# A change to a kernel

A Trainium2 kernel in Tile for eight cores. Each change is traced through the code before it is run; then its result is given, and at the end why.

## The inputs

From the reference program:

~~~python
D_MODEL = 1024
BATCH = 1
SEQ = 256
DEPTH = 1
MIX_DIM = D_MODEL
HEAD_DIM = 64
ATTN_DIM = MIX_DIM // 2
N_ATTN_HEADS = ATTN_DIM // HEAD_DIM
POOL_DIM = MIX_DIM - ATTN_DIM
POOL_WINDOWS = (2, 4, 8, 16)
N_POOL_GROUPS = len(POOL_WINDOWS)
POOL_GROUP_DIM = POOL_DIM // N_POOL_GROUPS
Q_BLOCK = 128
IN_DIM = POOL_DIM + 3 * ATTN_DIM + N_ATTN_HEADS
N_EXPERT_GROUPS = 4
EXPERTS_PER_GROUP = 8
TOP_K = 2
D_EXPERT = D_MODEL // 2
PLE_DIM = 256
EPS = 1e-6
kernel_name = "hybrid_pool_fox_hmoe_ple"
_drawn_inputs = setup_float32
def setup_float32(seed: int = 0) -> dict:
    key = jax.random.key(0)
    ks = jax.random.split(key, 24)
    L, D, H = DEPTH, D_MODEL, N_ATTN_HEADS
    G, E, F = N_EXPERT_GROUPS, EXPERTS_PER_GROUP, D_EXPERT
    nrm = lambda k, shape, fan_in: jax.random.normal(k, shape, jnp.float32) * (fan_in ** -0.5)
    gain = lambda k, shape: 1.0 + 0.02 * jax.random.normal(k, shape, jnp.float32)
    return {
        "x": jax.random.normal(ks[0], (BATCH, SEQ, D), jnp.float32),
        "p": jax.random.normal(ks[1], (L, BATCH, SEQ, PLE_DIM), jnp.float32),
        "g_mix": gain(ks[2], (L, D)),
        "w_in": nrm(ks[3], (L, D, IN_DIM), D),
        "b_f": jnp.linspace(1.0, 4.0, H, dtype=jnp.float32)[None, :] + 0.1 * jax.random.normal(ks[4], (L, H), jnp.float32),
        "w_pool": nrm(ks[5], (L, N_POOL_GROUPS, POOL_GROUP_DIM, POOL_GROUP_DIM), POOL_GROUP_DIM),
        "s_pool": gain(ks[6], (L, POOL_DIM)),
        "w_out": nrm(ks[7], (L, MIX_DIM, D), MIX_DIM),
        "g_ffn": gain(ks[8], (L, D)),
        "w_grp": nrm(ks[9], (L, D, G), D),
        "b_grp": 0.01 * jax.random.normal(ks[10], (L, G), jnp.float32),
        "w_rt": nrm(ks[11], (L, D, G * E), D),
        "b_rt": 0.01 * jax.random.normal(ks[12], (L, G * E), jnp.float32),
        "w_e_gate": nrm(ks[13], (L, G, E, D, F), D),
        "w_e_up": nrm(ks[14], (L, G, E, D, F), D),
        "w_e_down": nrm(ks[15], (L, G, E, F, D), F),
        "g_ple": gain(ks[16], (L, D)),
        "w_ple_gate": nrm(ks[17], (L, D, D), D),
        "w_ple_proj": nrm(ks[18], (L, PLE_DIM, D), PLE_DIM),
        "g_final": gain(ks[19], (D,)),
    }
def setup_float32(seed=0):
    import zlib
    import numpy as np
    out = dict(_drawn_inputs(seed))
    spreads = {}
    factors = {'s_pool': 2.706,
     'b_grp': 8.0,
     'b_rt': 17.559,
     'g_ple': 64.0,
     'g_final': 8.009,
     'g_ffn': 3.869}
    for name, (base, spread) in spreads.items():
        noise = np.random.default_rng([zlib.crc32(name.encode()), seed]).standard_normal(out[name].shape)
        drawn = base * np.exp(spread * noise) if base else spread * noise
        out[name] = __import__('jax').numpy.asarray(drawn.astype(out[name].dtype))
    for name, factor in factors.items():
        out[name] = (out[name] * factor).astype(out[name].dtype)
    return out
def setup_inputs():
    return {k: jnp.asarray(v).astype(jnp.bfloat16) for k, v in setup_float32(0).items()}
~~~

## The kernel

This version passes the check below. Parts that the changes do not touch are left out, as marked.

~~~python
import numpy as np
import concourse.bass as bass
from concourse import mybir
BF = mybir.dt.bfloat16
F32 = mybir.dt.float32
ALU = mybir.AluOpType
ACT = mybir.ActivationFunctionType
AX = mybir.AxisListType
G = [list(range(8))]
D, S = 1024, 256
KD = 8
NE = 4
CAP = 32
EPS = 1e-6
NEG = -1e30
PAIR = ("core_a", "core_b")
ALL = ("core_a", "core_b", "hbm")
def input_shard_spec():
    return {
        "w_e_gate": (None, PAIR, "hbm", None, None),
        "w_e_up": (None, PAIR, "hbm", None, None),
        "w_e_down": (None, PAIR, "hbm", None, None),
        "w_pool": (None, PAIR, None, "hbm"),
        "s_pool": (None, ALL),
        "b_f": (None, ALL),
        "w_ple_gate": (None, None, ALL),
        "w_ple_proj": (None, None, ALL),
        "g_final": (ALL,),
    }
def place_tables():
    out = np.zeros((8, 128, S), np.float32)
    for c in range(8):
        for q in range(128):
            out[c, q, 128 * (q // 16 % 2) + 16 * c + q % 16] = 1.0
    return out
def kernel(tc, ins, outs):
    nc = tc.nc
    V, A, T, P, Q = nc.vector, nc.scalar, nc.tensor, nc.gpsimd, nc.sync
    wtab = nc.inline_tensor(np.repeat(np.array([2, 2, 4, 4, 8, 8, 16, 16], np.float32), 128).reshape(8, 128), name="window_table")
    places = nc.inline_tensor(place_tables().astype(mybir.dt.np(BF)), name="place_tables")
    pid = nc.sync.partition_id()
    with (
        tc.sbuf_pool(name="big", bufs=1) as big,
        tc.sbuf_pool(name="sb", bufs=1) as sb,
        tc.psum_pool(name="ps", bufs=1) as ps,
    ):
        def pa(shape, dt=F32, name="pa"):
            return ps.tile(shape, dt, tag="A", bufs=2, name=name)
        def pb(shape, dt=F32, name="pb"):
            return ps.tile(shape, dt, tag="B", bufs=2, name=name)
        def pc(shape, dt=F32, name="pc"):
            return ps.tile(shape, dt, tag="C", bufs=4, name=name)
        x0 = sb.tile([128, 2, D], BF, name="x0", tag="s1")
        xap = ins["x"][0]
        for a in range(2):
            Q.dma_start(out=x0[:, a, :], in_=xap[a * 128 : (a + 1) * 128, :])
        g8 = sb.tile([8, 128], BF, name="g8")
        A.dma_start(out=g8[:], in_=ins["g_mix"][0].rearrange("(k p) -> k p", p=128))
        g8f = sb.tile([8, 128], BF, name="g8f")
        A.dma_start(out=g8f[:], in_=ins["g_ffn"][0].rearrange("(k p) -> k p", p=128))
        wr_b = sb.tile([128, KD, 36], BF, name="wr_b")
        A.dma_start(out=wr_b[:, :, 4:36], in_=ins["w_rt"][0].rearrange("(k p) c -> p k c", p=128))
        win = big.tile([128, KD, 336], BF, name="win")
        wsrc = ins["w_in"][0].rearrange("(k p) c -> p k c", p=128)
        pg = nc.sync.snap(pid // 2)
        for i in range(2):
            Q.dma_start(out=win[:, :, 64 * i : 64 * i + 64], in_=wsrc[:, :, bass.ds(pid * 64 + 512 * (i + 1), 64)])
        Q.dma_start(out=win[:, :, 128:129], in_=wsrc[:, :, bass.ds(pid + 2048, 1)])
        bf_b = sb.tile([128, 1], BF, name="bf_b")
        Q.dma_start(out=bf_b[:], in_=ins["b_f"][0:1, :].broadcast_to([128, 1]))
        Q.dma_start(out=win[:, :, 144:272], in_=wsrc[:, :, bass.ds(pg * 128, 128)])
        Q.dma_start(out=win[:, :, 272:336], in_=wsrc[:, :, bass.ds(pid * 64 + 1536, 64)])
        win_w = sb.tile([128, 1], F32, name="win_w")
        Q.dma_start(out=win_w[:], in_=wtab[bass.ds(pid, 1), :].rearrange("o p -> p o"))
        wpool_b = sb.tile([128, 64], BF, name="wpool_b")
        Q.dma_start(out=wpool_b[:], in_=ins["w_pool"][0, 0])
        sp_b = sb.tile([64, 1], BF, name="sp_b")
        Q.dma_start(out=sp_b[:], in_=ins["s_pool"][0].rearrange("(p o) -> p o", o=1))
        wout = big.tile([128, D], BF, name="wout")
        Q.dma_start(out=wout[0:64, :], in_=ins["w_out"][0, bass.ds(pid * 64, 64), :])
        Q.dma_start(out=wout[64:128, :], in_=ins["w_out"][0, bass.ds(pid * 64 + 512, 64), :])
        big_dmas = []
        def load(out, in_):
            d = Q.dma_start(out=out, in_=in_)
            if len(big_dmas) >= 4:
                tc.add_manual_dep(d.ins, big_dmas[-4].ins.name,
                                  mybir.DependencyInfo(mybir.DependencyClass.Sync, mybir.DependencyReason.DATA),
                                  reason="pace the weight stream")
            big_dmas.append(d)
        g4 = sb.tile([4, 256], BF, name="g4")
        br_b = sb.tile([1, 36], BF, name="br_b")
        pin = sb.tile([128, 2, 256], BF, name="pin")
        g8p = sb.tile([8, 128], BF, name="g8p")
        gfin = sb.tile([128, 128], BF, name="gfin")
        place = sb.tile([128, S], BF, name="place")
        xo = sb.tile([32, D], BF, name="xo")
        small = [
            (wr_b[:, :, 0:4], ins["w_grp"][0].rearrange("(k p) c -> p k c", p=128)),
            (g4[:], ins["g_ffn"][0].rearrange("(j f) -> j f", j=4)),
            (xo[0:16, :], xap[bass.ds(pid * 16, 16), :]),
            (xo[16:32, :], xap[bass.ds(pid * 16 + 128, 16), :]),
            (br_b[:, 0:4], ins["b_grp"][0:1, :]),
            (br_b[:, 4:36], ins["b_rt"][0:1, :]),
            (g8p[:], ins["g_ple"][0].rearrange("(j q) -> j q", j=8)),
            (gfin[:], ins["g_final"].rearrange("(o q) -> o q", o=1).broadcast_to([128, 128])),
            (place[:], places[bass.ds(pid, 1), :, :].rearrange("o p t -> (o p) t")),
        ]
        wg = big.tile([128, NE, KD, 512], BF, name="wg")
        wu = big.tile([128, NE, KD, 512], BF, name="wu")
        wd = big.tile([128, NE, 4, D], BF, name="wd")
        for w, n in ((wg, "w_e_gate"), (wu, "w_e_up")):
            for h in range(4):
                for e in range(NE):
                    load(w[:, e, h * 2 : h * 2 + 2, :],
                         ins[n][0, 0, e].rearrange("(k p) f -> p k f", p=128)[:, h * 2 : h * 2 + 2, :])
                    if small:
                        o, i_ = small.pop(0)
                        Q.dma_start(out=o, in_=i_)
        for j in range(4):
            for e in range(NE):
                load(wd[:, e, :, j * 256 : (j + 1) * 256],
                     ins["w_e_down"][0, 0, e].rearrange("(k p) f -> p k f", p=128)[:, :, j * 256 : (j + 1) * 256])
        wpg = big.tile([128, 8, 128], BF, name="wpg")
        wpp = big.tile([128, 2, 128], BF, name="wpp")
        load(pin[:], ins["p"][0, 0].rearrange("(a p) f -> p a f", p=128))
        load(wpp[:], ins["w_ple_proj"][0].rearrange("(k p) q -> p k q", p=128))
        for j in range(8):
            Q.dma_start(out=wpg[16 * j : 16 * j + 16, :, :],
                        in_=ins["w_ple_gate"][0, 128 * j : 128 * j + 128, :].rearrange("(r i) q -> i r q", r=8))
        with tc.manual_schedule(engines={mybir.EngineType.PE, mybir.EngineType.Activation, mybir.EngineType.DVE}):
            diff = sb.tile([128, 128], F32, name="diff")
            P.iota(diff[:], pattern=[[1, 128]], base=0, channel_multiplier=-1, allow_small_or_imprecise_dtypes=True)
            half = sb.tile([128, 2], F32, name="half")
            P.memset(half[:], -0.5)
            uinc = sb.tile([128, 256], F32, name="uinc")
            P.memset(uinc[:, 128:256], 1.0)
            onesb = sb.tile([128, 128], BF, name="onesb")
            P.memset(onesb[:], 1.0)
            scv = sb.tile([128, 1], F32, name="scv")
            P.memset(scv[:], 1.0)
            e4a = sb.tile([4, 128], F32, name="e4a")
            P.iota(e4a[:], pattern=[[1, 128]], base=0, channel_multiplier=-32, allow_small_or_imprecise_dtypes=True)
            tpos = sb.tile([128, 128], F32, name="tpos")
            P.iota(tpos[:], pattern=[[1, 128]], base=1, channel_multiplier=0, allow_small_or_imprecise_dtypes=True)
            slot2 = sb.tile([128, 128], F32, name="slot2")
            P.iota(slot2[:], pattern=[[1, 128]], base=CAP - 1000, channel_multiplier=0, allow_small_or_imprecise_dtypes=True)
            slot = sb.tile([128, CAP], F32, name="slot")
            P.iota(slot[:], pattern=[[1, CAP]], base=-1000, channel_multiplier=0, allow_small_or_imprecise_dtypes=True)
            dblk = sb.tile([128, 128], F32, name="dblk")
            for b in range(4):
                P.iota(dblk[32 * b : 32 * b + 32, :], pattern=[[0, 4], [1, 32]], base=0, channel_multiplier=-1,
                       allow_small_or_imprecise_dtypes=True)
            lg = sb.tile([32, 8], F32, name="lg")
            P.memset(lg[:], NEG)
            key = sb.tile([32, 8], F32, name="key")
            P.memset(key[:], 3e38)
            key2 = sb.tile([32, 8], F32, name="key2")
            P.memset(key2[:], 3e38)
            idb = sb.tile([128, 128], BF, name="idb")
            V.tensor_scalar(idb[:], diff[:], 0.0, None, ALU.is_equal)
            id8 = sb.tile([128, 128], BF, name="id8")
            V.tensor_scalar(id8[:], diff[:], 0.0, 0.125, ALU.is_equal, ALU.mult)
            id32 = sb.tile([128, 128], F32, name="id32")
            V.tensor_scalar(id32[:], diff[:], 0.0, None, ALU.is_equal)
            V.tensor_scalar(uinc[:, 0:128], diff[:], 0.0, None, ALU.is_ge)
            ustr = sb.tile([128, 128], BF, name="ustr")
            V.tensor_scalar(ustr[:], diff[:], 0.0, None, ALU.is_gt)
            mneg = sb.tile([128, 128], BF, name="mneg")
            V.tensor_scalar(mneg[:], diff[:], 0.0, NEG, ALU.is_gt, ALU.mult)
            blk = sb.tile([128, 128], F32, name="blk")
            V.tensor_scalar(blk[:], dblk[:], 0.0, None, ALU.is_equal)
            wide = sb.tile([128, 240], BF, name="wide")
            P.memset(wide[:], 0.0)
            with nc.allow_low_precision("the sum of one-hot rows is exact"):
                V.tensor_reduce(wide[:, 112:128], idb[:].rearrange("p (r i) -> p i r", i=16), AX.X, ALU.add)
            e4b = sb.tile([4, 128], F32, name="e4b")
            V.tensor_scalar(e4b[:], e4a[:], 32.0, None, ALU.is_lt)
            e4 = sb.tile([4, 128], BF, name="e4")
            V.scalar_tensor_tensor(e4[:], e4a[:], 0.0, e4b[:], ALU.is_ge, ALU.mult)
            def rstd(src, n, name, mul=1.0):
                v_ = sb.tile([128, n], F32, name=name + "_v")
                V.tensor_scalar(v_[:], src, mul / D, EPS * mul, ALU.mult, ALU.add)
                r_ = sb.tile([128, n], F32, name=name + "_r")
                P.tensor_tensor(r_[:], v_[:], half[:, 0:n], ALU.pow)
                return r_
            def heat(n, pool=pa):
                warm = pool([128, 128], name="warm")
                for _ in range(n):
                    T.matmul(warm[:], idb[:], id8[:], start=True, stop=True)
            def heat4(n):
                warm = pc([128, 512], name="warm")
                for _ in range(n):
                    T.matmul(warm[:], idb[:], wout[:, 0:512], start=True, stop=True)
            heat(10, pb)
            gps = pa([128, 8], BF, "gps")
            T.transpose(gps[:], g8[:], idb[0:8, 0:8])
            gT = sb.tile([128, 8], F32, name="gT")
            V.tensor_copy(gT[:], gps[:])
            gpf = pa([128, 8], BF, "gpf")
            T.transpose(gpf[:], g8f[:], idb[0:8, 0:8])
            gfT = sb.tile([128, 8], F32, name="gfT")
            V.tensor_copy(gfT[:], gpf[:])
            gw = sb.tile([128, KD, 36], F32, name="gw")
            ghl = sb.tile([128, KD, 2, 36], BF, name="ghl")
            P.tensor_tensor(gw[:], wr_b[:], gfT[:].rearrange("p (k o) -> p k o", o=1).broadcast_to([128, KD, 36]), ALU.mult)
            P.tensor_copy(ghl[:, :, 0, :], gw[:])
            P.tensor_tensor(ghl[:, :, 1, :], gw[:], ghl[:, :, 0, :], ALU.subtract)
            ss0 = sb.tile([128, 2], F32, name="ss0")
            junk = sb.tile([128, D], BF, name="junk")
            xts = [pc([128, 2, 256], BF, "xt") for q in range(4)]
            for a in range(2):
                A.activation(junk[:], x0[:, a, :], ACT.Square, accum_out=ss0[:, a : a + 1])
                for k in range(KD):
                    T.transpose(xts[k // 2][:, k % 2, a * 128 : a * 128 + 128], x0[:, a, k * 128 : k * 128 + 128], idb[:])
            heat(6, pb)
            xh = sb.tile([128, KD, 256], BF, name="xh", tag="s3")
            xl = sb.tile([128, KD, 256], BF, name="xl", tag="s4")
            z = sb.tile([128, 2, 336], F32, name="z")
            zqs = [pa([128, 144], name="zq") for a in range(2)]
            korder = (0, 2, 4, 6, 1, 3, 5, 7)
            def zmm(zt, a, k, src, c0, c1):
                T.matmul(zt[:, 0 : c1 - c0], src[:, k, a * 128 : a * 128 + 128], win[:, k, c0:c1],
                         start=(src is xh and k == 0), stop=(src is xl and k == KD - 1))
            for i, k in enumerate(korder):
                xt = xts[k // 2][:, k % 2, :]
                A.activation(xh[:, k, :], xt, ACT.Copy, scale=gT[:, k : k + 1])
                V.scalar_tensor_tensor(xl[:, k, :], xt, gT[:, k : k + 1], xh[:, k, :], ALU.mult, ALU.subtract)
                if i == 1:
                    rs0 = rstd(ss0[:], 2, "n0")
            for i in range(KD + 1):
                for a in range(2):
                    if i < KD:
                        zmm(zqs[a], a, korder[i], xh, 0, 129)
                for a in range(2):
                    if i > 0:
                        zmm(zqs[a], a, korder[i - 1], xl, 0, 129)
            bf32 = sb.tile([128, 1], F32, name="bf32")
# ... lines 238 to 247 left out
            fl = sb.tile([128, 2], F32, name="fl")
            V.tensor_scalar(fl[:], z[:, :, 128], bf32[:], None, ALU.add)
            nab = sb.tile([128, 2], F32, name="nab")
            V.scalar_tensor_tensor(nab[:], fl[:], -1.0, fl[:], ALU.mult, ALU.min)
            A.activation(nab[:], nab[:], ACT.Softplus)
            qT = sb.tile([64, 256], F32, name="qT")
            kT = sb.tile([64, 256], F32, name="kT")
            A.mul(qT[:], qk[:, 0, :], 0.125)
            V.tensor_copy(kT[:], qk[:, 1, :])
            nlf = sb.tile([128, 2], F32, name="nlf")
            V.scalar_tensor_tensor(nlf[:], fl[:], 0.0, nab[:], ALU.min, ALU.subtract)
            nlb = sb.tile([128, 2, 128], F32, name="nlb")
# ... lines 260 to 263 left out
            mx = sb.tile([128, 2], F32, name="mx")
            sm = sb.tile([128, 2], F32, name="sm")
            rsm = sb.tile([128, 2], F32, name="rsm")
            pr = sb.tile([128, 2, 256], F32, name="pr", tag="s5")
            prn = sb.tile([128, 2, 256], F32, name="prn", tag="s6")
            sps = [pa([128, 256], name="sp") for a in range(2)]
            def scores(a):
                n = 128 * (a + 1)
                sp = sps[a]
                T.matmul(sp[:, 0:n], qT[:, a * 128 : a * 128 + 128], kT[:, 0:n], start=True, stop=False)
                T.matmul(sp[:, 0:n], nlb[:, 0, :], uinc[:, 0:n], start=False, stop=False)
                if a == 1:
                    T.matmul(sp[:, 128:256], nlb[:, 1, :], uinc[:, 0:128], start=False, stop=False)
                T.matmul(sp[:, n - 128 : n], idb[:], mneg[:], start=False, stop=True)
            def soft(a):
                n = 128 * (a + 1)
                V.tensor_reduce(mx[:, a : a + 1], sps[a][:, 0:n], AX.X, ALU.max, negate=True)
                A.activation(pr[:, a, 0:n], sps[a][:, 0:n], ACT.Exp, bias=mx[:, a : a + 1], accum_out=sm[:, a : a + 1])
            def norm(a):
                n = 128 * (a + 1)
                V.reciprocal(rsm[:, a : a + 1], sm[:, a : a + 1])
                V.tensor_scalar(prn[:, a, 0:n], pr[:, a, 0:n], rsm[:, a : a + 1], None, ALU.mult)
# ... lines 286 to 288 left out
            mtab = sb.tile([128, 3, 128], F32, name="mtab")
            band = sb.tile([128, 2, 128], F32, name="band")
            rcnt = sb.tile([128, 128], F32, name="rcnt")
            rwin = sb.tile([128, 1], F32, name="rwin")
            V.tensor_scalar(band[:, 0, :], diff[:], win_w[:], None, ALU.is_lt)
            V.tensor_scalar(band[:, 1, :], diff[:], 128.0, win_w[:], ALU.add, ALU.is_lt)
            V.tensor_scalar(rcnt[:], tpos[:], win_w[:], None, ALU.min)
            V.reciprocal(rcnt[:], rcnt[:])
# ... lines 297 to 309 left out
            norm(1)
            wpool = sb.tile([128, 64], F32, name="wpool")
            V.tensor_copy(wpool[:], wpool_b[:])
            V.tensor_copy(scv[0:64, :], sp_b[:])
            wop = pa([128, KD, 128], BF, "wop")
            for k in range(KD):
                T.transpose(wop[:, k, :], wout[:, k * 128 : k * 128 + 128], idb[:])
            woT = sb.tile([128, KD, 128], BF, name="woT")
            A.copy(woT[:], wop[:])
            ops = []
            for a in range(2):
                for h in range(2):
                    op = pc([128, 512], name="op")
                    T.matmul(op[:], id8[:], x0[:, a, 512 * h : 512 * h + 512], start=True, stop=False)
                    ops.append(op)
            dp = pb([128, 256], name="dp")
            T.matmul(dp[:, 0:128], z[:, 0, 144:272], mtab[:, 0, :], start=True, stop=True)
            T.matmul(dp[:, 128:256], z[:, 0, 144:272], mtab[:, 1, :], start=True, stop=False)
            pt = pa([128, 3, 128], name="pt")
            T.transpose(pt[:, 0, :], prn[:, 0, 0:128], id32[:])
            T.matmul(dp[:, 128:256], z[:, 1, 144:272], mtab[:, 2, :], start=False, stop=True)
            dT = sb.tile([128, 256], F32, name="dT")
            V.tensor_copy(dT[:], dp[:])
            T.transpose(pt[:, 1, :], prn[:, 1, 0:128], id32[:])
            T.transpose(pt[:, 2, :], prn[:, 1, 128:256], id32[:])
            Mp = pa([128, 2, 36], name="Mp")
            for k in range(KD):
                T.matmul(Mp[:], woT[:, k, :], ghl[:, k, :, :], start=(k == 0), stop=(k == KD - 1))
            prT = sb.tile([128, 3, 128], F32, name="prT")
            A.copy(prT[:], pt[:])
            mxs = [pb([128, 128], name="mixp") for a in range(2)]
            for a in range(2):
                T.matmul(mxs[a][0:64, :], wpool[:], dT[:, a * 128 : a * 128 + 128], start=True, stop=True)
# ... lines 343 to 345 left out
            M0 = sb.tile([128, 36], F32, name="M0")
            V.tensor_copy(M0[:], Mp[:, 0, :])
            M1 = sb.tile([128, 36], F32, name="M1")
            V.tensor_tensor(M1[:], M0[:], Mp[:, 1, :], ALU.add)
            Mh = sb.tile([128, 36], BF, name="Mh")
            V.tensor_copy(Mh[:], M1[:])
            Ml = sb.tile([128, 36], BF, name="Ml")
            V.tensor_tensor(Ml[:], M1[:], Mh[:], ALU.subtract)
            mh = sb.tile([128, 256], BF, name="mh")
            ml = sb.tile([128, 256], BF, name="ml")
            for a in range(2):
                c = slice(a * 128, a * 128 + 128)
                A.activation(mh[:, c], mxs[a][:], ACT.Copy, scale=scv[:])
                V.scalar_tensor_tensor(ml[:, c], mxs[a][:], scv[:], mh[:, c], ALU.mult, ALU.subtract)
            parts = [sb.tile([128, D], BF, name="part%d" % a, tag="s2%d" % a) for a in range(2)]
            for a in range(2):
                for h in range(2):
                    T.matmul(ops[2 * a + h][:], mh[:, a * 128 : a * 128 + 128], wout[:, 512 * h : 512 * h + 512], start=False, stop=True)
                A.copy(parts[a][:, 0:512], ops[2 * a][:])
                V.tensor_copy(parts[a][:, 512:1024], ops[2 * a + 1][:])
            plp = pa([128, 2, 36], name="plp")
            for a in range(2):
                c = slice(a * 128, a * 128 + 128)
# ... lines 369 to 371 left out
            pl = sb.tile([128, 2, 36], F32, name="pl")
            A.copy(pl[:], plp[:])
            recs = [sb.tile([128, 4, 256], BF, name="rec%d" % a, tag="r%d" % a) for a in range(2)]
            plr = sb.tile([32, 9, 36], F32, name="plr")
            with tc.collective(replica_groups=G, shared_outs=[recs[0][:], recs[1][:], plr[:, 0:8, :]], sems=3) as cc:
                incs = [cc.remote_dma_broadcast_einops(recs[a][:].rearrange("p j f -> p (j f)"), parts[a][:], remote_sem=cc.sems[a],
                                                       rearrange="R (S p) f -> S (R p) f") for a in range(2)]
                i2 = cc.remote_dma_broadcast_einops(plr[:, 0:8, :], pl[:], remote_sem=cc.sems[2], rearrange="R (S p) a e -> S (a p) R e")
                for a in range(2):
                    cc.wait_inc(cc.sems[a], incs[a], acquire=[recs[a][:]])
                cc.wait_inc(cc.sems[2], i2, acquire=[plr[:, 0:8, :]])
            xop = pb([128, KD, 32], BF, "xop")
            for k in range(KD):
                T.transpose(xop[:, k, :], xo[:, k * 128 : k * 128 + 128], idb[0:32, 0:32])
            xoT = sb.tile([128, KD, 32], BF, name="xoT")
            V.tensor_copy(xoT[:], xop[:])
            xlp = pb([32, 36], name="xlp")
            for k in range(KD):
                for i in range(2):
                    T.matmul(xlp[:], xoT[:, k, :], ghl[:, k, i, :], start=(k == 0 and i == 0), stop=(k == KD - 1 and i == 1))
            A.copy(plr[:, 8, :], xlp[:])
            heat4(0)
            gain = sb.tile([128, 256], F32, name="gain")
            gps2 = pb([128, 256], name="gps2")
            T.matmul(gps2[:], e4[:], g4[:], start=True, stop=True)
            A.copy(gain[:], gps2[:])
            gpl = sb.tile([128, 1], F32, name="gpl")
            gqp = pb([128, 8], BF, "gqp")
            T.transpose(gqp[:], g8p[:], idb[0:8, 0:8])
            ownp = pa([128, 16], BF, "ownp")
            T.transpose(ownp[:], place[0:16, 0:128], idb[0:16, 0:16])
            gq = sb.tile([128, 8], F32, name="gq")
            V.tensor_copy(gq[:], gqp[:])
            gx = sb.tile([128, 8, 16], F32, name="gx")
            V.tensor_tensor(gx[:], ownp[:].rearrange("p (o i) -> p o i", o=1).broadcast_to([128, 8, 16]),
                            gq[:].rearrange("p (j o) -> p j o", o=1).broadcast_to([128, 8, 16]), ALU.mult)
            glp = pa([128, 1], name="glp")
            T.matmul(glp[:], gx[:].rearrange("p j i -> p (j i)"), uinc[:, 255:256], start=True, stop=True)
            V.tensor_scalar(gpl[:], glp[:], 16.0, None, ALU.mult)
            brp = pb([32, 36], name="brp")
            T.matmul(brp[:], onesb[0:1, 0:32], br_b[:], start=True, stop=True)
            br = sb.tile([32, 36], F32, name="br")
            V.tensor_copy(br[:], brp[:])
            lsum = sb.tile([32, 36], F32, name="lsum")
            V.tensor_reduce(lsum[:], plr[:].rearrange("p r e -> p e r"), AX.X, ALU.add)
            h1a = pa([128, 256], name="h1a")
            h1b = pb([128, 256], name="h1b")
            for a in range(2):
                for dst in (h1b, h1a):
# ... lines 421 to 424 left out
            s1 = sb.tile([128, 1], F32, name="s1_")
# ... lines 426 to 428 left out
            hg = sb.tile([128, 256], F32, name="hg")
            V.tensor_tensor(hg[:], h1a[:], gain[:], ALU.mult)
            rs1 = rstd(ssb[:], 1, "n1")
            m1b = sb.tile([128, 256], BF, name="m1b")
            A.activation(m1b[:], hg[:], ACT.Copy, scale=rs1[:])
            le = sb.tile([32, 32], F32, name="le")
            V.scalar_tensor_tensor(lg[:, 0:4], lsum[:, 0:4], rs1[0:32, :], br[:, 0:4], ALU.mult, ALU.add)
            V.scalar_tensor_tensor(le[:], lsum[:, 4:36], rs1[0:32, :], br[:, 4:36], ALU.mult, ALU.add)
            top = sb.tile([32, 8], F32, name="top")
            V.max(top[:], lg[:])
            V.tensor_copy(key[:, 0:1], top[:, 0:1])
            lgr = sb.tile([32, 8], F32, name="lgr")
            V.match_replace(lgr[:], key[:], lg[:], -3e38)
            pen = sb.tile([32, 4], F32, name="pen")
            V.tensor_scalar(pen[:], lgr[:, 0:4], -2e38, NEG, ALU.is_gt, ALU.mult)
            ngm = sb.tile([32, 1], F32, name="ngm")
            V.tensor_scalar(ngm[:], top[:, 0:1], -1.0, None, ALU.mult)
            ge = sb.tile([32, 4], F32, name="ge")
            gs = sb.tile([32, 1], F32, name="gs")
            A.activation(ge[:], lg[:, 0:4], ACT.Exp, bias=ngm[:], accum_out=gs[:])
            lm = sb.tile([32, 4, 8], F32, name="lm")
# ... lines 450 to 452 left out
            top2 = sb.tile([32, 8], F32, name="top2")
            V.max(top2[:], lmf)
            V.tensor_copy(key2[:, 0:2], top2[:, 0:2])
            lmr = sb.tile([32, 32], F32, name="lmr")
            V.match_replace(lmr[:], key2[:], lmf, -3e38)
            selm = sb.tile([32, 32], F32, name="selm")
            V.tensor_scalar(selm[:], lmr[:], -2e38, None, ALU.is_lt)
            nv1 = sb.tile([32, 1], F32, name="nv1")
            V.tensor_scalar(nv1[:], top2[:, 0:1], -1.0, None, ALU.mult)
            ee = sb.tile([32, 32], F32, name="ee")
            A.activation(ee[:], lmf, ACT.Exp, bias=nv1[:])
            e2 = sb.tile([32, 1], F32, name="e2")
            A.activation(e2[:], top2[:, 1:2], ACT.Exp, bias=nv1[:])
            den = sb.tile([32, 1], F32, name="den")
            V.scalar_tensor_tensor(den[:], e2[:], 1.0, gs[:], ALU.add, ALU.mult)
            rden = sb.tile([32, 1], F32, name="rden")
            V.reciprocal(rden[:], den[:])
            comb = sb.tile([32, 32], F32, name="comb")
            V.scalar_tensor_tensor(comb[:], ee[:], rden[:], selm[:], ALU.mult, ALU.mult)
            h1h = sb.tile([128, 256], BF, name="h1h")
            h1l = sb.tile([128, 256], BF, name="h1l")
            A.copy(h1h[:], h1b[:])
            V.tensor_tensor(h1l[:], h1a[:], h1h[:], ALU.subtract)
            mn = sb.tile([128, 8, 256], BF, name="mn", tag="s4")
            cb = sb.tile([128, 2, NE], F32, name="cb")
# ... lines 478 to 482 left out
            mask = sb.tile([128, 2, NE], BF, name="mask")
            V.tensor_scalar(mask[:], cb[:], 0.0, None, ALU.is_gt)
            base = [sb.tile([128, 2, 2, 256], F32, name="base%d" % h, tag="s2%d" % h) for h in range(2)]
# ... lines 486 to 502 left out
            pos = sb.tile([128, 2 * NE], F32, name="pos")
            V.scalar_tensor_tensor(pos[:], mask[:].rearrange("p a e -> p (a e)"), -1000.0,
                                   posp[:].rearrange("p a e -> p (a e)"), ALU.mult, ALU.add)
            sel = sb.tile([128, 2, 128], BF, name="sel")
# ... lines 507 to 510 left out
            cnt = sb.tile([1, 1], mybir.dt.int32, name="cnt")
            V.tensor_reduce(cnt[:], cntp[:], AX.X, ALU.max)
            pw = sb.tile([128, 2, 128], BF, name="pw")
# ... lines 514 to 518 left out
            xg = sb.tile([128, KD, 128], BF, name="xg", tag="s3")
# ... lines 520 to 533 left out
            pwT = sb.tile([128, 2, 128], BF, name="pwT")
# ... lines 535 to 538 left out
            with tc.If(most > CAP, preferred_fallthrough_block=True):
                xg2 = sb.tile([128, KD, 128], BF, name="xg2", tag="r0")
                fb = sb.tile([128, 2048], BF, name="fb", tag="r1")
                sg2 = sb.tile([128, 512], F32, name="sg2", tag="s5")
                ys2 = sb.tile([128, D], BF, name="ys2", tag="s6")
# ... lines 544 to 591 left out
            sg = sb.tile([128, 512], F32, name="sg", tag="s5")
            act = sb.tile([128, 512], BF, name="act")
            for dst, w in ((gt, wg), (up, wu)):
                for k in range(KD):
                    for e in range(NE):
                        r = slice(32 * e, 32 * e + 32)
                        T.matmul(dst[r, :], xg[:, k, r], w[:, e, k, :], start=(k == 0), stop=(k == KD - 1))
            A.activation(sg[:], gt[:], ACT.Silu)
            atp = pa([128, 4, 128], BF, "atp")
            aT = sb.tile([128, 4, 128], BF, name="aT")
            for h in range(2):
                V.tensor_tensor(act[:, h * 256 : h * 256 + 256], sg[:, h * 256 : h * 256 + 256], up[:, h * 256 : h * 256 + 256], ALU.mult)
                for f in (2 * h, 2 * h + 1):
                    T.transpose(atp[:, f, :], act[:, f * 128 : f * 128 + 128], idb[:])
                A.copy(aT[:, 2 * h : 2 * h + 2, :], atp[:, 2 * h : 2 * h + 2, :])
            ysl = sb.tile([128, 4, 256], BF, name="ysl", tag="s6")
            ysb = sb.tile([128, 4, 2, 256], BF, name="ysb", tag="s1")
            yrec = [sb.tile([128, 2, 256], BF, name="yrec%d" % j) for j in range(4)]
            def down(j):
                yp = pb([128, 256], name="yp")
                for f in range(4):
                    for e in range(NE):
                        r = slice(32 * e, 32 * e + 32)
                        T.matmul(yp[r, :], aT[:, f, r], wd[:, e, f, j * 256 : (j + 1) * 256], start=(f == 0), stop=(f == 3))
                A.copy(ysl[:, j, :], yp[:])
            def scat(j):
                for b in range(2):
                    sc = pc([128, 256], name="sc")
                    c = slice(b * 128, b * 128 + 128)
                    T.matmul(sc[:], ysl[:, j, c], pwT[:].rearrange("p a t -> p (a t)"), start=True, stop=True)
                    V.tensor_tensor(ysb[:, j, b, :], sc[:], base[j // 2][:, j % 2, b, :], ALU.add)
            down(0)
            down(1)
# ... lines 625 to 631 left out
            with tc.collective(replica_groups=G, shared_outs=[t[:] for t in yrec], sems=4) as cc:
                incs = [cc.remote_dma_broadcast_einops(yrec[j][:], ysb[:, j, :, :], remote_sem=cc.sems[j],
                                                       rearrange="R (S i) b t -> S (R i) b t") for j in range(4)]
                for j in range(4):
                    cc.wait_inc(cc.sems[j], incs[j], acquire=[yrec[j][:]])
            ysum = pa([128, 256], name="ysum")
            ysu2 = pc([128, 256], name="ysu2")
            for js in (range(6), range(6, 8)):
                for dst in (ysum, ysu2):
                    for jj in js:
                        T.matmul(dst[:], wide[:, 112 - 16 * jj : 240 - 16 * jj], yrec[jj // 2][:, jj % 2, :],
                                 start=(jj == 0), stop=(jj == 7))
            m2 = sb.tile([128, 256], BF, name="m2")
            V.tensor_scalar(m2[:], ysum[:], gpl[:], None, ALU.mult)
            sq = sb.tile([128, 256], BF, name="sq")
            A.activation(sq[:], ysu2[:], ACT.Square)
            h2 = sb.tile([128, 256], F32, name="h2")
            A.copy(h2[:], ysu2[:])
            heat4(2)
            ssp = pb([128, 2], name="ssp")
            for a in range(2):
                T.matmul(ssp[:, a : a + 1], sq[:, a * 128 : a * 128 + 128], onesb[:, 0:1], start=True, stop=True)
            sso = sb.tile([128, 2], F32, name="sso")
            V.tensor_copy(sso[:], ssp[:])
            ptp = pa([128, 2, 2, 128], BF, "ptp")
            for a in range(2):
                for k in range(2):
                    T.transpose(ptp[:, k, a, :], pin[:, a, k * 128 : k * 128 + 128], idb[:])
            pT = sb.tile([128, 2, 256], BF, name="pT")
            V.tensor_copy(pT[:], ptp[:].rearrange("p k a t -> p k (a t)"))
            pj = pb([128, 2, 128], name="pj")
            for a in range(2):
                for k in range(2):
                    T.matmul(pj[:, a, :], pT[:, k, a * 128 : a * 128 + 128], wpp[:, k, :], start=(k == 0), stop=(k == 1))
            heat4(3)
            proj = sb.tile([128, 2, 128], F32, name="proj")
            V.tensor_scalar(proj[:], pj[:], 0.5, None, ALU.mult)
            m2T = sb.tile([128, 8, 256], BF, name="m2T")
            ssr = sb.tile([128, 9, 2], F32, name="ssr")
            P.memset(ssr[:, 8, :], D * EPS)
            resT = sb.tile([128, 256], F32, name="resT")
            with tc.collective(replica_groups=G, shared_outs=[m2T[:], ssr[:, 0:8, :], resT[:]], sems=3) as cc:
                i1 = cc.remote_dma_broadcast_einops(m2T[:], m2[:], remote_sem=cc.sems[0], repeat="R p t -> S p R t")
                i2 = cc.remote_dma_broadcast_einops(ssr[:, 0:8, :], sso[:], remote_sem=cc.sems[1], repeat="R p a -> S p R a")
                i3 = cc.remote_dma_broadcast_einops(resT[:], h2[:], remote_sem=cc.sems[2], rearrange="R (S i) t -> S (R i) t")
# ... lines 677 to 679 left out
            gtp = [pc([128, 128], name="gtp") for a in range(2)]
            rsp = pa([128, 2, 128], name="rsp")
            for a in range(2):
                for r in range(8):
                    T.matmul(gtp[a][:], m2T[:, r, a * 128 : a * 128 + 128], wpg[:, r, :], start=(r == 0), stop=(r == 7))
                if a == 0:
                    for c in range(2):
                        T.transpose(rsp[:, c, :], resT[:, c * 128 : c * 128 + 128], id32[:])
            sst = sb.tile([128, 2], F32, name="sst")
            V.tensor_reduce(sst[:], ssr[:].rearrange("p r a -> p a r"), AX.X, ALU.add)
            rs2 = sb.tile([128, 2], F32, name="rs2")
            P.tensor_tensor(rs2[:], sst[:], half[:], ALU.pow)
            hp = sb.tile([128, 2, 128], F32, name="hp")
            V.tensor_tensor(hp[:], rsp[:], proj[:], ALU.add)
            th = sb.tile([128, 2, 128], F32, name="th")
            gv = sb.tile([128, 2, 128], F32, name="gv")
            h3 = sb.tile([128, 2, 128], F32, name="h3")
            og = sb.tile([128, 2, 128], BF, name="og")
            s3 = sb.tile([128, 2], F32, name="s3_")
            for a in range(2):
                A.activation(th[:, a, :], gtp[a][:], ACT.Tanh, scale=rs2[:, a : a + 1])
            for a in range(2):
                V.tensor_tensor(gv[:, a, :], th[:, a, :], proj[:, a, :], ALU.mult)
            for a in range(2):
                V.tensor_tensor(h3[:, a, :], gv[:, a, :], hp[:, a, :], ALU.add)
                A.activation(junk[:, a * 128 : a * 128 + 128], h3[:, a, :], ACT.Square, accum_out=s3[:, a : a + 1])
            for a in range(2):
                V.scalar_tensor_tensor(og[:, a, :], h3[:, a, :], 32.0, gfin[:], ALU.mult, ALU.mult)
            of = sb.tile([128, 8, 2, 128], BF, name="of")
            s3r = sb.tile([128, 9, 2], F32, name="s3r")
            P.memset(s3r[:, 8, :], D * EPS)
# ... lines 711 to 716 left out
            s3t = sb.tile([128, 2], F32, name="s3t")
            V.tensor_reduce(s3t[:], s3r[:].rearrange("p r a -> p a r"), AX.X, ALU.add)
            rs3 = sb.tile([128, 2], F32, name="rs3")
            P.tensor_tensor(rs3[:], s3t[:], half[:], ALU.pow)
            ob = sb.tile([128, 2, 8, 128], BF, name="ob")
# ... lines 722 to 728 left out
~~~

## The check

Each version is built for the chip and then run in the instruction-level simulator with its race detector on. The run must end, and the outputs must be finite and agree with the reference within bounds. A version can fail by a data race, a semaphore race, a deadlock, NaN or inf, wrong values, a read of memory that it has not written, or a refusal by the build. The simulator fills memory that was never written with NaN and refuses most reads of bytes that still belong to an earlier tile. Tile gives a tile its slot at its first write; tiles of one tag take their slots in the order in which the code first writes them, while other ready work may be reordered; a deadlock over slots is found when the kernel is built.

## Change 1, to the kernel above

~~~diff
--- before.py
+++ after.py
@@ -27,17 +27,14 @@
         "w_ple_proj": (None, None, ALL),
         "g_final": (ALL,),
     }
-def place_tables():
-    out = np.zeros((8, 128, S), np.float32)
-    for c in range(8):
-        for q in range(128):
-            out[c, q, 128 * (q // 16 % 2) + 16 * c + q % 16] = 1.0
-    return out
+def own_tokens():
+    q = np.arange(128)
+    return np.stack([128 * (q // 16 % 2) + 16 * c + q % 16 for c in range(8)]).astype(np.float32)
 def kernel(tc, ins, outs):
     nc = tc.nc
     V, A, T, P, Q = nc.vector, nc.scalar, nc.tensor, nc.gpsimd, nc.sync
     wtab = nc.inline_tensor(np.repeat(np.array([2, 2, 4, 4, 8, 8, 16, 16], np.float32), 128).reshape(8, 128), name="window_table")
-    places = nc.inline_tensor(place_tables().astype(mybir.dt.np(BF)), name="place_tables")
+    otab = nc.inline_tensor(own_tokens(), name="own_tokens")
     pid = nc.sync.partition_id()
     with (
         tc.sbuf_pool(name="big", bufs=1) as big,
@@ -56,10 +53,12 @@
             Q.dma_start(out=x0[:, a, :], in_=xap[a * 128 : (a + 1) * 128, :])
         g8 = sb.tile([8, 128], BF, name="g8")
         A.dma_start(out=g8[:], in_=ins["g_mix"][0].rearrange("(k p) -> k p", p=128))
-        g8f = sb.tile([8, 128], BF, name="g8f")
-        A.dma_start(out=g8f[:], in_=ins["g_ffn"][0].rearrange("(k p) -> k p", p=128))
-        wr_b = sb.tile([128, KD, 36], BF, name="wr_b")
-        A.dma_start(out=wr_b[:, :, 4:36], in_=ins["w_rt"][0].rearrange("(k p) c -> p k c", p=128))
+        gfb = sb.tile([128, KD], BF, name="gfb")
+        A.dma_start(out=gfb[:], in_=ins["g_ffn"][0].rearrange("(p k) -> p k", k=KD))
+        wrt = sb.tile([128, KD, 32], BF, name="wrt")
+        A.dma_start(out=wrt[:], in_=ins["w_rt"][0].rearrange("(p k) c -> p k c", k=KD))
+        wgr = sb.tile([128, KD, 4], BF, name="wgr")
+        A.dma_start(out=wgr[:], in_=ins["w_grp"][0].rearrange("(p k) c -> p k c", k=KD))
         win = big.tile([128, KD, 336], BF, name="win")
         wsrc = ins["w_in"][0].rearrange("(k p) c -> p k c", p=128)
         pg = nc.sync.snap(pid // 2)
@@ -91,19 +90,18 @@
         br_b = sb.tile([1, 36], BF, name="br_b")
         pin = sb.tile([128, 2, 256], BF, name="pin")
         g8p = sb.tile([8, 128], BF, name="g8p")
-        gfin = sb.tile([128, 128], BF, name="gfin")
-        place = sb.tile([128, S], BF, name="place")
+        gf1 = sb.tile([1, 128], BF, name="gf1")
+        otok = sb.tile([128, 1], F32, name="otok")
         xo = sb.tile([32, D], BF, name="xo")
         small = [
-            (wr_b[:, :, 0:4], ins["w_grp"][0].rearrange("(k p) c -> p k c", p=128)),
             (g4[:], ins["g_ffn"][0].rearrange("(j f) -> j f", j=4)),
             (xo[0:16, :], xap[bass.ds(pid * 16, 16), :]),
             (xo[16:32, :], xap[bass.ds(pid * 16 + 128, 16), :]),
             (br_b[:, 0:4], ins["b_grp"][0:1, :]),
             (br_b[:, 4:36], ins["b_rt"][0:1, :]),
             (g8p[:], ins["g_ple"][0].rearrange("(j q) -> j q", j=8)),
-            (gfin[:], ins["g_final"].rearrange("(o q) -> o q", o=1).broadcast_to([128, 128])),
-            (place[:], places[bass.ds(pid, 1), :, :].rearrange("o p t -> (o p) t")),
+            (gf1[:], ins["g_final"].rearrange("(o q) -> o q", o=1)),
+            (otok[:], otab[bass.ds(pid, 1), :].rearrange("o p -> p o")),
         ]
         wg = big.tile([128, NE, KD, 512], BF, name="wg")
         wu = big.tile([128, NE, KD, 512], BF, name="wu")
@@ -146,6 +144,9 @@
             P.iota(slot2[:], pattern=[[1, 128]], base=CAP - 1000, channel_multiplier=0, allow_small_or_imprecise_dtypes=True)
             slot = sb.tile([128, CAP], F32, name="slot")
             P.iota(slot[:], pattern=[[1, CAP]], base=-1000, channel_multiplier=0, allow_small_or_imprecise_dtypes=True)
+            itok = sb.tile([128, S], F32, name="itok", tag="s5")
+            P.iota(itok[:], pattern=[[1, S]], base=0, channel_multiplier=0, allow_small_or_imprecise_dtypes=True)
+            place = sb.tile([128, S], BF, name="place")
             dblk = sb.tile([128, 128], F32, name="dblk")
             for b in range(4):
                 P.iota(dblk[32 * b : 32 * b + 32, :], pattern=[[0, 4], [1, 32]], base=0, channel_multiplier=-1,
@@ -196,13 +197,11 @@
             T.transpose(gps[:], g8[:], idb[0:8, 0:8])
             gT = sb.tile([128, 8], F32, name="gT")
             V.tensor_copy(gT[:], gps[:])
-            gpf = pa([128, 8], BF, "gpf")
-            T.transpose(gpf[:], g8f[:], idb[0:8, 0:8])
-            gfT = sb.tile([128, 8], F32, name="gfT")
-            V.tensor_copy(gfT[:], gpf[:])
             gw = sb.tile([128, KD, 36], F32, name="gw")
             ghl = sb.tile([128, KD, 2, 36], BF, name="ghl")
-            P.tensor_tensor(gw[:], wr_b[:], gfT[:].rearrange("p (k o) -> p k o", o=1).broadcast_to([128, KD, 36]), ALU.mult)
+            gfk = gfb[:].rearrange("p (k o) -> p k o", o=1)
+            P.tensor_tensor(gw[:, :, 0:4], wgr[:], gfk.broadcast_to([128, KD, 4]), ALU.mult)
+            P.tensor_tensor(gw[:, :, 4:36], wrt[:], gfk.broadcast_to([128, KD, 32]), ALU.mult)
             P.tensor_copy(ghl[:, :, 0, :], gw[:])
             P.tensor_tensor(ghl[:, :, 1, :], gw[:], ghl[:, :, 0, :], ALU.subtract)
             ss0 = sb.tile([128, 2], F32, name="ss0")
@@ -313,7 +312,7 @@
             V.tensor_copy(scv[0:64, :], sp_b[:])
             wop = pa([128, KD, 128], BF, "wop")
             for k in range(KD):
-                T.transpose(wop[:, k, :], wout[:, k * 128 : k * 128 + 128], idb[:])
+                T.transpose(wop[:, k, :], wout[:].rearrange("p (q k) -> p k q", k=KD)[:, k, :], idb[:])
             woT = sb.tile([128, KD, 128], BF, name="woT")
             A.copy(woT[:], wop[:])
             ops = []
@@ -382,7 +381,7 @@
                 cc.wait_inc(cc.sems[2], i2, acquire=[plr[:, 0:8, :]])
             xop = pb([128, KD, 32], BF, "xop")
             for k in range(KD):
-                T.transpose(xop[:, k, :], xo[:, k * 128 : k * 128 + 128], idb[0:32, 0:32])
+                T.transpose(xop[:, k, :], xo[:].rearrange("p (q k) -> p k q", k=KD)[:, k, :], idb[0:32, 0:32])
             xoT = sb.tile([128, KD, 32], BF, name="xoT")
             V.tensor_copy(xoT[:], xop[:])
             xlp = pb([32, 36], name="xlp")
@@ -395,6 +394,11 @@
             gps2 = pb([128, 256], name="gps2")
             T.matmul(gps2[:], e4[:], g4[:], start=True, stop=True)
             A.copy(gain[:], gps2[:])
+            V.tensor_scalar(place[:], itok[:], otok[:], None, ALU.is_equal)
+            gfin = sb.tile([128, 128], BF, name="gfin")
+            gfp = pb([128, 128], name="gfp")
+            T.matmul(gfp[:], onesb[0:1, :], gf1[:], start=True, stop=True)
+            A.copy(gfin[:], gfp[:])
             gpl = sb.tile([128, 1], F32, name="gpl")
             gqp = pb([128, 8], BF, "gqp")
             T.transpose(gqp[:], g8p[:], idb[0:8, 0:8])
@@ -642,7 +646,8 @@
                         T.matmul(dst[:], wide[:, 112 - 16 * jj : 240 - 16 * jj], yrec[jj // 2][:, jj % 2, :],
                                  start=(jj == 0), stop=(jj == 7))
             m2 = sb.tile([128, 256], BF, name="m2")
-            V.tensor_scalar(m2[:], ysum[:], gpl[:], None, ALU.mult)
+            V.tensor_scalar(m2[:, 0:128], ysum[:, 0:128], gpl[:], None, ALU.mult)
+            A.activation(m2[:, 128:256], ysu2[:, 128:256], ACT.Copy, scale=gpl[:])
             sq = sb.tile([128, 256], BF, name="sq")
             A.activation(sq[:], ysu2[:], ACT.Square)
             h2 = sb.tile([128, 256], F32, name="h2")
@@ -689,8 +694,6 @@
             V.tensor_reduce(sst[:], ssr[:].rearrange("p r a -> p a r"), AX.X, ALU.add)
             rs2 = sb.tile([128, 2], F32, name="rs2")
             P.tensor_tensor(rs2[:], sst[:], half[:], ALU.pow)
-            hp = sb.tile([128, 2, 128], F32, name="hp")
-            V.tensor_tensor(hp[:], rsp[:], proj[:], ALU.add)
             th = sb.tile([128, 2, 128], F32, name="th")
             gv = sb.tile([128, 2, 128], F32, name="gv")
             h3 = sb.tile([128, 2, 128], F32, name="h3")
@@ -699,9 +702,9 @@
             for a in range(2):
                 A.activation(th[:, a, :], gtp[a][:], ACT.Tanh, scale=rs2[:, a : a + 1])
             for a in range(2):
-                V.tensor_tensor(gv[:, a, :], th[:, a, :], proj[:, a, :], ALU.mult)
-            for a in range(2):
-                V.tensor_tensor(h3[:, a, :], gv[:, a, :], hp[:, a, :], ALU.add)
+                V.scalar_tensor_tensor(gv[:, a, :], th[:, a, :], 1.0, proj[:, a, :], ALU.add, ALU.mult)
+            for a in range(2):
+                V.tensor_tensor(h3[:, a, :], gv[:, a, :], rsp[:, a, :], ALU.add)
                 A.activation(junk[:, a * 128 : a * 128 + 128], h3[:, a, :], ACT.Square, accum_out=s3[:, a : a + 1])
             for a in range(2):
                 V.scalar_tensor_tensor(og[:, a, :], h3[:, a, :], 32.0, gfin[:], ALU.mult, ALU.mult)
~~~

### Trace

**Step 1. The hunks in order.**
- `place_tables` becomes `own_tokens`, an [8,128] fp32 table `otab` in DRAM.
- `g8f` and `wr_b` become `gfb` [128,8], `wrt` [128,8,32] and `wgr` [128,8,4], loaded on the Activation queue with `d = 8p + k`.
- `gfin` and `place` leave the DMA list. `gf1` [1,128] and `otok` [128,1] enter it, and the `w_grp` entry goes.
- `itok` [128,256] fp32, tag `"s5"`, is written by a Pool iota. `place` stays an untagged SBUF tile, now declared after it.
- `gpf` and `gfT` go, and `gw` is built by two Pool multiplies.
- The transposes for `wop` and `xop` read columns `8q + k`.
- DVE builds `place` from `itok` and `otok` after the `gain` copy. `gfin` comes from a K=1 matmul into `gfp`, tag B.
- `m2` is split between DVE and ACT.
- `hp` goes, `gv` gains +1, and `h3` adds `rsp` straight from PSUM.

**Step 2. Own-token table.** For core c and partition q the old table had a 1 at column `128 * (q // 16 % 2) + 16 * c + q % 16`. The new table holds that column number. At c=0, q=0 it is 0; at c=3, q=17 it is 128+48+1 = 177; at c=7, q=127 it is 128+112+15 = 255. `itok` holds 0..255 along the free dimension, and `is_equal` against the per-partition `otok` gives the same one-hot rows. Every number is exact in fp32, and 0/1 is exact in bf16. `otok` arrives by the same access shape as `win_w`: [1,128] rearranged to [128,1]. The values agree.

**Step 3. The re-indexed contraction.** Could `ghl` and its partners use different row orders? `wrt` and `wgr` are `"(p k) c -> p k c"` with k=8, so partition p, index k is row 8p+k. `gfb` is `"(p k) -> p k"`, the same. `woT[:, k, :]` is the transpose of `wout` columns `"p (q k) -> p k q"` at k, so its partition q is column 8q+k. `xoT` matches. For k=0 the rows are 0, 8, ..., 1016; for k=3 they are 3, 11, ..., 1019; for k=7 they are 7, 15, ..., 1023. Together they cover 1024 rows once. The stepped source is a later dimension within its partition's row (step 8 elements, last column 1023), so it stays in the tile. The transposes' outputs remain unit-step in `wop[:, k, :]` and `xop[:, k, :]`, so the 2-byte pairing rule of the Trainium skill's PSUM page is met. The order is consistent.

**Step 4. The Pool multiplies.** `gw[:, :, 0:4]` and `gw[:, :, 4:36]` together write all 36 columns before `P.tensor_copy(ghl[:, :, 0, :], gw[:])`. All operands are SBUF. The broadcast of `gfk` has shapes [128,8,4] and [128,8,32], equal to the other inputs. No printed line still names `gfT`, `g8f` or `wr_b`; the left-out lines cannot be checked for them.

**Step 5. The lifetime of `itok`.** Tag `"s5"` lies in pool `sb`, `bufs=1`: one slot. The printed tiles with that tag, in the order of first writing, are `itok`, `pr`, `sg2` (inside the `If`) and `sg`.
- First write of `itok`: `P.iota(itok[:], ...)` in the constants block.
- Only printed read of `itok`: `V.tensor_scalar(place[:], itok[:], otok[:], None, ALU.is_equal)`, after `A.copy(gain[:], gps2[:])`.
- First write of `pr`: `A.activation(pr[:, a, 0:n], sps[a][:, 0:n], ACT.Exp, ...)` in `soft`.
- Reads of `pr`: `V.tensor_scalar(prn[:, a, 0:n], pr[:, a, 0:n], rsm[...], ...)` in `norm`.

Does the read of `itok` come before `pr` needs the slot? `norm(1)` is a printed call, just before `wpool` is built. The `place` line stands after the first collective, the `xlp` matmuls and the `gain` copy, far below `norm(1)`. So `itok` is still live when `pr` must be written.

**Step 6. Can any order let `itok` finish first?** The block is `tc.manual_schedule(engines={PE, Activation, DVE})`, so DVE keeps the code's order: `norm(1)` before the `place` comparison. The chain is:
1. `pr`'s first write on ACT needs slot s5, which `itok` holds until all its accessors are done.
2. `itok`'s last accessor is the `place` comparison on DVE.
3. DVE reaches that line only after `norm(1)`.
4. `norm(1)` reads `pr[:, 1, :]`, and also `sm[:, 1:2]`, both written by the ACT instruction of `soft(1)`.
5. That ACT instruction needs `pr` to have its slot, back to 1.

The calls of `soft` are in left-out lines, but `norm(1)` needs their result wherever they stand, and it is printed above the comparison. The cycle therefore does not rest on an unseen line. A second path closes it too: `T.transpose(pt[:, 0, :], prn[:, 0, 0:128], id32[:])` precedes the `xlp` and `gps2` matmuls on PE.

**Step 7. Could the slot be something other than shared?** `pr` is [128,2,256] fp32, 2048 bytes per partition, and `itok` is 1024 bytes. The slot is sized to the largest, and `bufs=1` is not overridden in `sb.tile(..., tag="s5")`. With the order of first writing fixed as written, `pr` cannot take s5 ahead of `itok`: the iota stands earlier. Were `pr` first, `itok` would wait for `pr`'s last read; the code does not write it so. One slot and two overlapping lives remain, and that cycle over slots is visible at build time.

**Step 8. `gfp` in tag B.** The sequence around it is `xop`, `xlp`, `gps2`, `gfp`, `gqp`, `brp`, `h1b` with two slots. `gfp` follows `xlp`, whose last read is `A.copy(plr[:, 8, :], xlp[:])`; `gqp` follows `gps2`, read by `A.copy(gain[:], gps2[:])`. Both reads come earlier in ACT order, so no ring forms here. The matmul uses `onesb[0:1, :]` (1×128) and `gf1` (1×128) and gives 128×128; multiplying by 1.0 and copying to bf16 returns the same bf16 values.

**Step 9. The tail.** `m2[:, 0:128]` comes from `ysum` on DVE and `m2[:, 128:256]` from `ysu2` on ACT: different tiles, hence different banks, and both accumulate the same products. `gpl` is [128,1] fp32 in SBUF, legal as an activation scale. Previously h3 = th·proj + rsp + proj; now (th+1)·proj + rsp, the same algebra. `V.tensor_tensor(h3, gv, rsp)` has a single PSUM input, within the limit of one that the Trainium skill's PSUM page gives for VectorE. Keeping `rsp` until then creates no printed conflict in tag A.

**Step 10. Weighing.** Arithmetic, indices, operands and the other buffers hold up. The single fault is `itok` parked in s5 with its reader placed after `norm(1)`. It is certain on every schedule, because DVE order is fixed, and it is met at the build, before any value is computed. Nothing ranks ahead of it. The forecast is a deadlock over the s5 slot: `pr` waits for `itok`'s release, and that release waits behind `norm(1)`, which waits for `pr`.

Verdict before the run: it deadlocks (chance of passing: 3 in 100).

### Result

The version deadlocked.

~~~text
concourse.bass_interp.DeadlockException: Deadlock detected!
Tile pr_418 (needed by I-426, InstActivation from kernel.py::280) is waiting for a slot of tag 's5' of pool 'sb' (bufs=1); all of that tag's slots are held by itok_231.
Tile wop_472 (needed by I-473, InstMatmult from kernel.py::315) is waiting for a slot of tag 'A' of pool 'ps' (bufs=2); all of that tag's slots are held by sp_420, sp_421.
If the tiles on a line above must be live at the same time, raise bufs= for their tag or give some of them another tag.
Core 0, ins I-463, InstActivation from kernel.py::280 deadlocked waiting for instruction I-426, InstActivation from kernel.py::280 to start in instruction I-463
Core 0, ins I-464, InstReciprocal from kernel.py::283 deadlocked waiting for instruction I-426, InstActivation from kernel.py::280 to complete in instruction I-464
Core 0, ins I-465, InstTensorScalarPtr from kernel.py::284 deadlocked waiting for instruction I-426, InstActivation from kernel.py::280 to complete in instruction I-465
Core 0, ins I-465, InstTensorScalarPtr from kernel.py::284 deadlocked waiting for instruction I-464, InstReciprocal from kernel.py::283 to complete in instruction I-465
Core 0, ins I-466, InstTensorScalarPtr from kernel.py::308 deadlocked waiting for instruction I-465, InstTensorScalarPtr from kernel.py::284 to start in instruction I-466
Core 0, ins I-467, InstReciprocal from kernel.py::283 deadlocked waiting for instruction I-463, InstActivation from kernel.py::280 to complete in instruction I-467
Core 0, ins I-467, InstReciprocal from kernel.py::283 deadlocked waiting for instruction I-466, InstTensorScalarPtr from kernel.py::308 to start in instruction I-467
Core 0, ins I-468, InstTensorScalarPtr from kernel.py::284 deadlocked waiting for instruction I-463, InstActivation from kernel.py::280 to complete in instruction I-468
[cut]
~~~

## Trying a fix

Steps 5 and 6 found this fault: `pr_418`, first written by I-426, waits for the one slot of tag `s5`, held by `itok_231`. `wop_472` waiting behind `sp_420` and `sp_421` in tag `A` follows from it. `itok` needs bytes outside `s5`; an untagged tile supplies them and keeps the comparison late, after the late load of `otok`.

~~~diff
--- before.py
+++ after.py
@@ -145,5 +145,5 @@
             slot = sb.tile([128, CAP], F32, name="slot")
             P.iota(slot[:], pattern=[[1, CAP]], base=-1000, channel_multiplier=0, allow_small_or_imprecise_dtypes=True)
-            itok = sb.tile([128, S], F32, name="itok", tag="s5")
+            itok = sb.tile([128, S], F32, name="itok")
             P.iota(itok[:], pattern=[[1, S]], base=0, channel_multiplier=0, allow_small_or_imprecise_dtypes=True)
             place = sb.tile([128, S], BF, name="place")
~~~

With its own slot, `itok` no longer holds `s5`, so `pr` starts, `norm` completes and `sps` frees tag `A`. The price is 1024 bytes per partition, the same as the removed `hp`; `g8f` and `gfT` also went, which about pays for `gf1`, `gfb` and `otok`. SBUF should therefore still fit. A fault hidden in the later hunks, such as the longer life of `rsp` against left-out lines, is the remaining risk and looks small. Chance of passing: 91 in 100.

The patched version passed the check.

The run confirms that untagging `itok` lets the version pass with every other hunk of change 1 kept; it was not run on a chip. The patch cures the fault and adds no order. It gives up only the sharing of `s5`, 1024 bytes per partition, and SBUF held them. The other hunks passed together, so none is proven alone, and the run does not show how much space is left.

## Why change 1 failed

Tiles of one tag in a pool with `bufs=1`, where `bufs` is not overridden for the tag, get the slot in the order of their first writes in the code, and a tile keeps it until its last use is done. Here the last use of `itok`, the `place` comparison, stands behind `norm(1)` on DVE, and `norm(1)` needs `pr`, the next tile of the tag. Before the change `itok` did not exist, so among the printed lines `pr` was the first tile of `"s5"` and waited for no earlier one.

On a chip. The build stops while the instructions are being ordered, so no program exists and nothing reaches a chip.

The trace in hindsight. The forecast was right, by the real cause. Steps 5 and 6 decided it, and they hold.

Step 6's "A second path closes it too" is incomplete: the comparison reads neither `xlp` nor `gps2`. One link is `V.tensor_copy(xoT[:], xop[:])`, which stands before it on DVE and needs transposes behind `pt` on PE.

Recounted: 177 and 255 in step 2, columns to 1023 in step 3, 2048 and 1024 bytes in step 7. The `soft` calls are in left-out lines, which step 6 said and did not need.

To carry over. When a new tile borrows a tag that has one slot, compare its last use, in each engine's kept order, with the first write of the next tile of that tag. If that use stands behind work that needs the later tile, the slot can never pass on.
